# Gathered cumulative sum and projection: prefix sums and carries moved from two-tile groups to single 128-row tiles, with the PSUM ring and semaphore counts redone to match

A Trainium2 kernel in Tile, reviewed for correctness before it was run.

## The reference

~~~python
import numpy as np
def setup_inputs():
    B, S, N, D = (16, 4096, 2048, 512)
    return {'x': np.random.randn(B, S, D).astype(np.float32), 'indices': np.sort(np.stack([np.random.choice(S, N, replace=False) for _ in range(B)]), axis=1).astype(np.int64), 'w': np.random.randn(D, D).astype(np.float32)}
def reference(x, indices, w):
    B, S, D = x.shape
    N = indices.shape[1]
    b_idx = np.arange(B)[:, None]
    gathered = x[b_idx, indices, :].copy()
    cs = np.cumsum(gathered, axis=1)
    return np.matmul(cs, w).astype(np.float32)
import numpy as _np_drawn
_drawn = setup_inputs
def setup_inputs():
    _np_drawn.random.seed(137565180)
    return _drawn()
~~~

## The kernel before

This version deadlocked:

~~~text
DeadlockException: Deadlock detected!
simulate(): machine quiescent with 41 timeline(s) still parked — deadlock:
  core 0 I-110: parked on SemWait { wait: SyncWait { sync_type: semaphore, id: 148, ant_name: Some("s_e"), wait_mode: sem_ge_imm, wait_value: Some(1), wait_reg: None }, receive_overhead_ns: 0 }
  core 0 I-1310: parked on SemWait { wait: SyncWait { sync_type: semaphore, id: 145, ant_name: Some("s_a"), wait_mode: sem_ge_imm, wait_value: Some(2), wait_reg: None }, receive_overhead_ns: 11 }
  core 0 I-1702: parked on DeviceAcquire { device: Engine { engine: PE, component: WAIT_STAGE }, role: OTHER, parts: DeviceParts { mask: 65535, mode: 0 } }
  core 0 I-1702: parked on SemWait { wait: SyncWait { sync_type: semaphore, id: 146, ant_name: Some("s_d"), wait_mode: sem_ge_imm, wait_value: Some(2), wait_reg: None }, receive_overhead_ns: 29 }
  core 0 I-1703: parked on DeviceAcquire { device: Engine { engine: PE, component: WAIT_STAGE }, role: OTHER, parts: DeviceParts { mask: 65535, mode: 0 } }
  core 0 I-1704: parked on DeviceAcquire { device: Engine { engine: PE, component: WAIT_STAGE }, role: OTHER, parts: DeviceParts { mask: 65535, mode: 0 } }
  core 0 I-1705: parked on DeviceAcquire { device: Engine { engine: PE, component: WAIT_STAGE }, role: OTHER, parts: DeviceParts { mask: 65535, mode: 0 } }
  core 0 I-1706: parked on DeviceAcquire { device: Engine { engine: PE, component: WAIT_STAGE }, role: OTHER, parts: DeviceParts { mask: 65535, mode: 0 } }
[cut]
~~~

~~~python
from contextlib import ExitStack
import concourse.bass as bass
import concourse.tile as tile
from concourse import bass_utils, mybir
from concourse._compat import with_exitstack
P = 128
FP32 = mybir.dt.float32
FP16 = mybir.dt.float16
U32 = mybir.dt.uint32
class Lane:
    def __init__(self, eng):
        self.eng = eng
        self.seen = {}
    def need(self, sem, value):
        if value > 0 and self.seen.get(sem.num, 0) < value:
            self.eng.wait_ge(sem, value)
            self.seen[sem.num] = value
@with_exitstack
def kernel_body(
    ctx: ExitStack,
    tc: tile.TileContext,
    x: bass.AP,
    indices: bass.AP,
    w: bass.AP,
    out: bass.AP,
):
    nc = tc.nc
    B, S, D = x.shape
    N = indices.shape[1]
    R = 2
    Q = P // R
    DC = D // P
    NT = N // P
    T = B * NT
    G = T // R
    GB = NT // R
    KI = T // P
    FIRST = 2 * R
    NG = 16
    NH = 4
    NA = 2
    NB = 2
    NC = 4
    NO = 8
    AH = 2
    assert R == 2 and D == 512 and N % (R * P) == 0 and T % P == 0
    x_flat = x.rearrange("b s d -> (b s) d")
    const = ctx.enter_context(tc.tile_pool(name="const", bufs=1))
    ps = ctx.enter_context(tc.tile_pool(name="ps", bufs=1, space=bass.MemoryType.PSUM))
    idx_first = const.tile([P, FIRST, 2], U32)
    idx64 = const.tile([P, KI, 2 * P], U32)
    idxf = const.tile([P, KI, P], FP32)
    idxg = const.tile([P, KI, P], U32)
    w32 = const.tile([P, DC, D], FP32)
    w16 = const.tile([P, DC, D], FP16)
    ut = const.tile([P, R, P], FP16)
    ident = const.tile([P, P], FP32)
    zeros = const.tile([P, D], FP16)
    spare = const.tile([P, 1], FP16)
    g32 = [const.tile([P, R, D], FP32, name=f"g32_{i}") for i in range(NG // R)]
    g16 = [const.tile([P, R, D], FP16, name=f"g16_{i}") for i in range(NH)]
    cst = [const.tile([P, DC, R, P], FP16, name=f"cst{i}") for i in range(NC)]
    ob = [const.tile([P, R, D], FP32, name=f"ob{i}") for i in range(NO)]
    pa = [ps.tile([P, DC, R, P], FP32, name=f"pa{i}") for i in range(NA)]
    pb = [ps.tile([P, R, D], FP32, name=f"pb{i}") for i in range(NB)]
    ctx.enter_context(tc.tile_critical(no_gpsimd_drain=True))
    def sem(name):
        return tc.alloc_semaphore(name)
    s_z, s_ut, s_wc, s_if, s_pt, s_prep, s_c0, s_c1 = (
        sem(f"s_{n}") for n in ("z", "ut", "wc", "if", "pt", "prep", "c0", "c1")
    )
    s_first = [sem(f"s_first{k}") for k in range(2)]
    s_w = [sem(f"s_w{c}") for c in range(DC)]
    s_idx = [sem(f"s_idx{k}") for k in range(KI)]
    s_el = [sem(f"s_el{j}") for j in range(R)]
    s_ol = [sem(f"s_ol{j}") for j in range(R)]
    s_g = [sem(f"s_g{i}") for i in range(NG)]
    s_o = [sem(f"s_o{i}") for i in range(NO)]
    s_c = sem("s_c")
    s_a = sem("s_a")
    s_d = sem("s_d")
    s_b = sem("s_b")
    s_e = sem("s_e")
    pool, pe, dve, act, sp = (
        Lane(e) for e in (nc.gpsimd, nc.tensor, nc.vector, nc.scalar, nc.sync)
    )
    def gather(t):
        g, r = divmod(t, R)
        if g >= NG // R:
            pool.need(s_c0, R)
            pool.need(s_c, g - NG // R)
        if t < FIRST:
            pool.need(s_first[g], 16)
            ap = idx_first[:, t, 0:1]
        else:
            pool.need(s_prep, t // P + 1)
            ap = idxg[:, t // P, t % P : t % P + 1]
        nc.gpsimd.indirect_dma_start(
            out=g32[g % (NG // R)][:, r, :],
            out_offset=None,
            in_=x_flat,
            in_offset=bass.IndirectOffsetOnAxis(ap=ap, axis=0),
            element_offset=(t // NT) * S * D,
        ).then_inc(s_g[t % NG], 16)
    def cast(g):
        for t in range(R * g, R * g + R):
            act.need(s_g[t % NG], 16 * (t // NG + 1))
        nc.scalar.copy(out=g16[g % NH][:], in_=g32[g % (NG // R)][:]).then_inc(s_c, 1)
    def cast_tile(t, done):
        g, r = divmod(t, R)
        act.need(s_g[t % NG], 16 * (t // NG + 1))
        nc.scalar.copy(out=g16[g % NH][:, r], in_=g32[g % (NG // R)][:, r]).then_inc(done, 1)
    def sums(t):
        g, r = divmod(t, R)
        if g in (0, G - 1):
            pe.need(s_c1 if g else s_c0, r + 1)
        else:
            pe.need(s_c, g)
        pe.need(s_d, g - NA + 1)
        for c in range(DC):
            mm = nc.tensor.matmul(
                out=pa[g % NA][:, c] if r == 0 else pa[g % NA][:, c, :, Q:],
                lhsT=g16[g % NH][:, r, c * P : (c + 1) * P],
                rhs=ut[:] if r == 0 else ut[:, :, :Q],
                start=(r == 0 and c * R * P % D == 0),
                stop=(r == R - 1 and (c + 1) * R * P % D == 0),
            )
        if r == R - 1:
            mm.then_inc(s_a, 1)
    def carry(g):
        dve.need(s_a, g + 1)
        dst = cst[g % NC]
        if g % GB == 0:
            nc.vector.tensor_copy(out=dst[:], in_=pa[g % NA][:]).then_inc(s_d, 1)
            return
        last = cst[(g - 1) % NC][:, :, R - 1, P - 1 : P]
        dve.need(s_d, g)
        nc.vector.tensor_tensor(
            out=dst[:],
            in0=pa[g % NA][:],
            in1=last.unsqueeze(2).broadcast_to([P, DC, R, P]),
            op=mybir.AluOpType.add,
        ).then_inc(s_d, 1)
    def project(g, j):
        pe.need(s_d, min(g + 1 + j, G))
        for c in range(DC):
            mm = nc.tensor.matmul(
                out=pb[g % NB][:, j],
                lhsT=cst[g % NC][:, c, j, :],
                rhs=w16[:, c, :],
                start=(c == 0),
                stop=(c == DC - 1),
            )
        if j == R - 1 or g == G - 1:
            mm.then_inc(s_b, 1)
    def drain(g):
        act.need(s_b, g + 1)
        nc.scalar.copy(out=ob[g % NO][:], in_=pb[g % NB][:]).then_inc(s_e, 1)
    def store(g):
        b, h = divmod(g, GB)
        dst = out[b, h * R * P : (h + 1) * R * P, :].rearrange("(p j) d -> p j d", j=R)
        sp.need(s_e, g + 1)
        nc.sync.dma_start(out=dst, in_=ob[g % NO][:]).then_inc(s_o[g % NO], 16)
    def drain_last(j, lane, copy):
        g = G - 1
        lane.need(s_o[g % NO], 16 * (g // NO))
        lane.need(s_b, g + j + 1)
        copy(out=ob[g % NO][:, j], in_=pb[g % NB][:, j]).then_inc(s_el[j], 1)
    def store_last():
        b, h = divmod(G - 1, GB)
        dst = out[b, h * R * P : (h + 1) * R * P, :].rearrange("(p j) d -> p j d", j=R)
        for j in range(R):
            sp.need(s_el[j], 1)
            nc.sync.dma_start(out=dst[:, j], in_=ob[(G - 1) % NO][:, j]).then_inc(s_ol[j], 16)
    with nc.allow_non_contiguous_dma(reason="a few indices, one per partition"):
        for k, eng in enumerate((nc.sync, nc.scalar)):
            t = k * R
            eng.dma_start(
                out=idx_first[:, t : t + R, :],
                in_=indices[0, t * P : (t + R) * P]
                .bitcast(U32)
                .rearrange("(t p w) -> p t w", p=P, w=2),
            ).then_inc(s_first[k], 16)
    idx_rows = indices.bitcast(U32).rearrange("b (t q) -> (b t) q", q=2 * P)
    for k in range(KI):
        nc.sync.dma_start(
            out=idx64[:, k, :], in_=idx_rows[k * P : (k + 1) * P, :]
        ).then_inc(s_idx[k], 16)
    for c in range(DC):
        nc.sync.dma_start(out=w32[:, c, :], in_=w[c * P : (c + 1) * P, :]).then_inc(s_w[c], 16)
    for g in range(G - 1):
        store(g)
    store_last()
    for g in range(G - NO, G - 1):
        sp.need(s_o[g % NO], 16 * (g // NO + 1))
    for j in range(R):
        sp.need(s_ol[j], 16)
    nc.gpsimd.memset(ident[:], 1.0).then_inc(s_ut, 1)
    nc.gpsimd.memset(ut[:], 1.0).then_inc(s_ut, 1)
    pool.need(s_ut, 2)
    nc.gpsimd.affine_select(
        out=ident[:],
        in_=ident[:],
        compare_op=mybir.AluOpType.is_equal,
        fill=0.0,
        base=0,
        pattern=[[-1, P]],
        channel_multiplier=1,
    ).then_inc(s_ut, 1)
    nc.gpsimd.affine_select(
        out=ut[:],
        in_=ut[:],
        compare_op=mybir.AluOpType.is_ge,
        fill=0.0,
        base=0,
        pattern=[[1, R], [R, P]],
        channel_multiplier=-1,
    ).then_inc(s_ut, 1)
    for t in range(T):
        gather(t)
    nc.gpsimd.drain()
    def busy(n):
        pe.need(s_z, 1)
        for _ in range(n):
            nc.tensor.matmul(
                out=pb[NB - 1][:, R - 1], lhsT=zeros[:, :P], rhs=zeros[:], start=True, stop=True
            )
    nc.vector.memset(zeros[:], 0.0).then_inc(s_z, 1)
    for k in range(KI):
        dve.need(s_idx[k], 16)
        nc.vector.tensor_copy(out=idxf[:, k, :], in_=idx64[:, k, 0::2]).then_inc(s_if, 1)
    busy(9)
    for k in range(KI):
        pe.need(s_ut, 3)
        pe.need(s_if, k + 1)
        nc.tensor.transpose(
            out=pb[k % NB][:, 0, :P], in_=idxf[:, k, :], identity=ident[:]
        ).then_inc(s_pt, 1)
    busy(5)
    for k in range(KI):
        dve.need(s_pt, k + 1)
        nc.vector.tensor_copy(out=idxg[:, k, :], in_=pb[k % NB][:, 0, :P]).then_inc(s_prep, 1)
    for c in range(DC // 2, DC):
        dve.need(s_w[c], 16)
        nc.vector.tensor_copy(out=w16[:, c, :], in_=w32[:, c, :]).then_inc(s_wc, 1)
    for g in range(G):
        carry(g)
    drain_last(0, dve, nc.vector.tensor_copy)
    pe.need(s_ut, 4)
    for t in range(R):
        sums(t)
    pe.need(s_prep, KI)
    pe.need(s_wc, DC)
    for j in range(R):
        project(0, j)
        sums(R + j)
    for t in range(2 * R, R * (AH + 1)):
        sums(t)
    for g in range(1, G - AH - 1):
        for j in range(R):
            sums(R * (g + AH) + j)
            project(g, j)
    project(G - 3, 0)
    project(G - 3, 1)
    sums(T - 2)
    project(G - 2, 0)
    sums(T - 1)
    project(G - 2, 1)
    pe.need(s_e, G - NB)
    project(G - 1, 0)
    project(G - 1, 1)
    act.need(s_z, 1)
    nc.scalar.copy(out=spare[:], in_=zeros[:, :1])
    for c in range(DC // 2):
        act.need(s_w[c], 16)
        nc.scalar.copy(out=w16[:, c, :], in_=w32[:, c, :]).then_inc(s_wc, 1)
    for t in range(R):
        cast_tile(t, s_c0)
    for g in range(1, AH + 1):
        cast(g)
    for g in range(G - 1):
        act.need(s_o[g % NO], 16 * (g // NO))
        if g + AH + 1 < G - 1:
            cast(g + AH + 1)
        elif g + AH + 1 == G - 1:
            for t in range(T - R, T):
                cast_tile(t, s_c1)
        drain(g)
    drain_last(1, act, nc.scalar.copy)
_INS = ['x', 'indices', 'w']
_OUTS = [((16, 2048, 512), 'float32')]
def kernel(**inputs):
    import numpy as _np
    import concourse.bacc as _bacc
    import concourse.tile as _tile
    from concourse import mybir as _mybir
    from concourse.bass_utils import run_bass_kernel_spmd as _run
    nc = _bacc.Bacc("TRN2", target_bir_lowering=False, num_devices=1)
    arrays, args = {}, []
    for name in _INS:
        a = _np.ascontiguousarray(inputs[name])
        if a.dtype.kind in "iu":
            a = a.astype(_np.int64)
        arrays[f"in_{name}_dram"] = a
        args.append(nc.dram_tensor(f"in_{name}_dram", a.shape, _mybir.dt.from_np(a.dtype), kind="ExternalInput").ap())
    for i, (shape, dtype) in enumerate(_OUTS):
        dt = _mybir.dt.from_np(_np.dtype(dtype))
        args.append(nc.dram_tensor(f"out_{i}_dram", shape, dt, kind="ExternalOutput").ap())
    with _tile.TileContext(nc) as tc:
        kernel_body(tc, *args)
    r = _run(nc, [arrays], core_ids=[0])
    got = tuple(r.results[0][f"out_{i}_dram"] for i in range(len(_OUTS)))
    return got[0]
~~~

## The change

The kernel gathers rows of `x` by index, forms the running sum along each batch with triangular matmuls plus a carried last column, and multiplies by `w`, all under hand-placed semaphores. The new version closes one prefix sum per 128-row tile in a single PSUM bank and adds the carry per tile, so `s_a` and `s_d` count 256 tiles instead of 128 groups. `project(g, 1)` then waits only on the first tile of the next group, whose sums are already queued on PE. An extra wait on `s_e` is placed before the projections at the tail.

~~~diff
--- before.py
+++ after.py
@@ -37,14 +37,14 @@
     KI = T // P
     FIRST = 2 * R
     NG = 16
     NH = 4
-    NA = 2
+    NA = 4
     NB = 2
     NC = 4
     NO = 8
     AH = 2
-    assert R == 2 and D == 512 and N % (R * P) == 0 and T % P == 0
+    assert D == 512 and N % (R * P) == 0 and T % P == 0
     x_flat = x.rearrange("b s d -> (b s) d")
     const = ctx.enter_context(tc.tile_pool(name="const", bufs=1))
     ps = ctx.enter_context(tc.tile_pool(name="ps", bufs=1, space=bass.MemoryType.PSUM))
     idx_first = const.tile([P, FIRST, 2], U32)
@@ -52,17 +52,17 @@
     idxf = const.tile([P, KI, P], FP32)
     idxg = const.tile([P, KI, P], U32)
     w32 = const.tile([P, DC, D], FP32)
     w16 = const.tile([P, DC, D], FP16)
-    ut = const.tile([P, R, P], FP16)
+    ut = const.tile([P, R, Q], FP16)
     ident = const.tile([P, P], FP32)
     zeros = const.tile([P, D], FP16)
     spare = const.tile([P, 1], FP16)
     g32 = [const.tile([P, R, D], FP32, name=f"g32_{i}") for i in range(NG // R)]
     g16 = [const.tile([P, R, D], FP16, name=f"g16_{i}") for i in range(NH)]
     cst = [const.tile([P, DC, R, P], FP16, name=f"cst{i}") for i in range(NC)]
     ob = [const.tile([P, R, D], FP32, name=f"ob{i}") for i in range(NO)]
-    pa = [ps.tile([P, DC, R, P], FP32, name=f"pa{i}") for i in range(NA)]
+    pa = [ps.tile([P, DC, R, Q], FP32, name=f"pa{i}") for i in range(NA)]
     pb = [ps.tile([P, R, D], FP32, name=f"pb{i}") for i in range(NB)]
     ctx.enter_context(tc.tile_critical(no_gpsimd_drain=True))
     def sem(name):
         return tc.alloc_semaphore(name)
@@ -115,35 +115,36 @@
         if g in (0, G - 1):
             pe.need(s_c1 if g else s_c0, r + 1)
         else:
             pe.need(s_c, g)
-        pe.need(s_d, g - NA + 1)
+        pe.need(s_d, t - NA + 1)
         for c in range(DC):
             mm = nc.tensor.matmul(
-                out=pa[g % NA][:, c] if r == 0 else pa[g % NA][:, c, :, Q:],
+                out=pa[t % NA][:, c],
                 lhsT=g16[g % NH][:, r, c * P : (c + 1) * P],
-                rhs=ut[:] if r == 0 else ut[:, :, :Q],
-                start=(r == 0 and c * R * P % D == 0),
-                stop=(r == R - 1 and (c + 1) * R * P % D == 0),
+                rhs=ut[:],
+                start=(c == 0),
+                stop=(c == DC - 1),
             )
-        if r == R - 1:
-            mm.then_inc(s_a, 1)
-    def carry(g):
-        dve.need(s_a, g + 1)
-        dst = cst[g % NC]
-        if g % GB == 0:
-            nc.vector.tensor_copy(out=dst[:], in_=pa[g % NA][:]).then_inc(s_d, 1)
+        mm.then_inc(s_a, 1)
+    def carry(t):
+        g, r = divmod(t, R)
+        dve.need(s_a, t + 1)
+        dst = cst[g % NC][:, :, :, r * Q : (r + 1) * Q]
+        if t % NT == 0:
+            nc.vector.tensor_copy(out=dst, in_=pa[t % NA][:]).then_inc(s_d, 1)
             return
-        last = cst[(g - 1) % NC][:, :, R - 1, P - 1 : P]
-        dve.need(s_d, g)
+        e = (r - 1) % R
+        last = cst[(t - 1) // R % NC][:, :, R - 1, e * Q + Q - 1 : e * Q + Q]
+        dve.need(s_d, t)
         nc.vector.tensor_tensor(
-            out=dst[:],
-            in0=pa[g % NA][:],
-            in1=last.unsqueeze(2).broadcast_to([P, DC, R, P]),
+            out=dst,
+            in0=pa[t % NA][:],
+            in1=last.unsqueeze(2).broadcast_to([P, DC, R, Q]),
             op=mybir.AluOpType.add,
         ).then_inc(s_d, 1)
     def project(g, j):
-        pe.need(s_d, min(g + 1 + j, G))
+        pe.need(s_d, min(R * (g + 1) + j, T))
         for c in range(DC):
             mm = nc.tensor.matmul(
                 out=pb[g % NB][:, j],
                 lhsT=cst[g % NC][:, c, j, :],
@@ -212,9 +213,9 @@
         in_=ut[:],
         compare_op=mybir.AluOpType.is_ge,
         fill=0.0,
         base=0,
-        pattern=[[1, R], [R, P]],
+        pattern=[[1, R], [R, Q]],
         channel_multiplier=-1,
     ).then_inc(s_ut, 1)
     for t in range(T):
         gather(t)
@@ -242,10 +243,10 @@
         nc.vector.tensor_copy(out=idxg[:, k, :], in_=pb[k % NB][:, 0, :P]).then_inc(s_prep, 1)
     for c in range(DC // 2, DC):
         dve.need(s_w[c], 16)
         nc.vector.tensor_copy(out=w16[:, c, :], in_=w32[:, c, :]).then_inc(s_wc, 1)
-    for g in range(G):
-        carry(g)
+    for t in range(T):
+        carry(t)
     drain_last(0, dve, nc.vector.tensor_copy)
     pe.need(s_ut, 4)
     for t in range(R):
         sums(t)
@@ -259,8 +260,9 @@
     for g in range(1, G - AH - 1):
         for j in range(R):
             sums(R * (g + AH) + j)
             project(g, j)
+    pe.need(s_e, G - 2 - NB)
     project(G - 3, 0)
     project(G - 3, 1)
     sums(T - 2)
     project(G - 2, 0)
~~~

## The check

The check is the build for the chip, then a run in the instruction-level simulator with its race detector on. The run must end, and the outputs must be finite and agree with the reference within bounds. The ways it can end:

A. it passes
B. a data race: two accesses to the same memory (SBUF, PSUM or DRAM) that nothing orders, a PSUM bank conflict among them
C. a semaphore race: a wait that different increments can meet, or an increment or clear that is not ordered with a wait and can change what the wait sees
D. deadlock or hang: instructions wait on each other for ever, whether the build finds the cycle, the simulator stops, or the run times out
E. NaN or inf turns up in an output or on the way
F. wrong values: finite, but they differ from the reference by more than the check allows
G. a read of memory that was never written or still holds another tile's data, or an access out of bounds
H. the build refuses the kernel: no space, an operand or instruction that the hardware rules do not allow, or a check of the builder such as low-precision accumulation
I. the chip stops the program with an error

## The review, before the run

Constants: T=256, G=128, NT=16, Q=64, NA=4, NB=2, NC=4, NH=4, AH=2.

**Old deadlock.** `project(0, 1)` used to wait for a carry whose sums came later on PE. It now waits for `s_d` >= 3, which is `carry(2)`, and `sums(2)` is issued just before it. At the tail, `project(125, 1)` wants 253 and `sums(253)` is already issued. `project(126, 1)` wants 255 after `sums(255)`, and group 127 is clamped to 256. No cycle found.

**Layout.** `ut` keeps j + 2q - k >= 0, so column (j, q) is the prefix at row 2q+j. Tile r lands at p = r*64+q, matching `r * Q : (r + 1) * Q` and the store's `(p j)` view. The carry column is j=1, q=63 of the previous tile's half. Correct.

**PSUM space and bits.** Each `pa` is 4*2*64 fp32, exactly one bank. Four of them plus two 2-bank `pb` tiles fill 8 banks. `start=(c == 0)` clears the whole bank's written-bits, and the other three chunks then overwrite disjoint columns. The PSUM page of the Trainium skill allows this.

**`pa` reuse.** `pe.need(s_d, t - NA + 1)` means `carry(t-4)` is done. Safe.

**`cst` reuse.** `carry(t)` waits for `s_a` >= t+1. `sums(t)` follows `project(g-4, 1)` in PE order. Safe. The read of `last` is covered by `dve.need(s_d, t)`.

**`g16` reuse.** `cast(g+3)` follows `drain(g-1)`, which waits for `s_b` >= g. By then the sums of group g-1 are finished. Safe.

**Gather ring, `ob`, `s_g`, `s_o`.** Counts are unchanged and consistent. The last values are 256 for the gather slots and for output slots 0 to 6. `drain_last` waits for 240 on slot 7, which is store 119.

**Numerics.** Carries are rounded to fp16 fifteen times per batch. Magnitudes are in the tens to low hundreds, so relative error is near 1e-3 and overflow is remote.

**`pb` reuse, the place that deserves least trust.** `project(g)` overwrites `pb[g % 2]`, which `drain(g-2)` reads on ACT. `project` has no wait on `s_e`. In the main loop the order comes indirectly. `sums(2*(g+2))` waits for `s_c` >= g+2. `cast(g+2)` sits in ACT trip g-1, after `drain(g-2)`. That is exactly enough.

The tail breaks this spacing, because `project` no longer runs two groups behind the sums:

- `project(125)` needs `drain(123)`. The new `pe.need(s_e, G - 2 - NB)` waits for 124, which covers drains 0 to 123. Safe.
- `project(127)` needs `drain(125)`. `pe.need(s_e, G - NB)` waits for 126. Safe.
- `project(126)` needs `drain(124)`, that is `s_e` >= 125. No such wait exists.

Indirect paths for `project(126)`:

- `sums(254)` waits for `s_c1` >= 1, and `sums(255)` for `s_c1` >= 2. Both casts are in ACT trip g=124, where `cast_tile(254)` and `cast_tile(255)` come before `drain(124)`. They prove only `drain(123)`.
- `s_d` >= 254 and 255 come from DVE carries, which depend on PE and never on ACT's drains.

So nothing orders PE writing `pb[0]` for group 126 after ACT reading `pb[0]` for group 124.

The timing is also adverse. After `cast_tile(254)`, PE needs only four N=128 matmuls before it starts `project(126, 0)`. ACT must still wait for the last gather and cast 512 columns of tile 255 before it begins `drain(124)`. The overwrite can land before or during the read. The result would be a PSUM race, and wrong rows of group 124 if it went unreported.

A wait `pe.need(s_e, G - 1 - NB)` before `project(G - 2, 0)` would close it. It would not deadlock, since `drain(124)` needs `project(124, 1)`, the gathers and earlier stores, not `project(126)`.

Chances: A 6%, B 83%, C 2%, D 2%, E 1%, F 4%, G 1%, H 1%, I 0%.

Forecast: B.

## The result

The version failed with a data race.

~~~text
PsumBankConflict: PSUM bank conflict (core 0): Activation READ(pb0_99) and the earlier PE WRITE(pb0_99) both use PSUM bank 4, partitions 0-31, and nothing orders them: the earlier instruction is PE instruction #2048 and engine Activation is only synchronized with PE instructions through #2032. Two engines may not access one 2048-byte PSUM bank within the same 32-partition quadrant at the same time, reads included and whether or not their bytes overlap (here partitions 0-127 on PE and 0-127 on Activation): the bank is one single-ported RAM per partition and the hardware does not arbitrate. On trn2 the NEFF runs to completion and NRT reports TRAINIUM_NC_ERROR_TYPE_PSUM_COLLISION (NRT_EXEC_COMPLETED_WITH_ERR, code 1004), a colliding read can return corrupted data and a colliding Activation or DVE write is mostly dropped; measured for every pairing of a PE write, an Activation read or write and a DVE read or write in one block, clean across quadrants and across banks. Order the two with a semaphore wait, or put them on different banks. (neuron-cc's scheduler fences such pairs, in a pass concourse does not run; Tile serializes the accesses to each PSUM bank.)
Prior Instruction I-4481 :  PE Matmult out=[dt.float32@pb0_99_set:[[1024, 128], [1, 512]]] in=[dt.float16@w16_66_set+1536:[[2048, 128], [1, 512]], dt.float16@cst2_85_set+768:[[1024, 128], [1, 128]]] start_tensor_calc=False stop_tensor_calc=True tile_size=(128, 128) tile_position=(0, 0) 
Current Instruction I-5260 : ACT TensorCopy wait:S[s_b]>=125 out=[dt.float32@ob4_91_set:[[1024, 128], [1, 1024]]] in=[dt.float32@pb0_99_set:[[1024, 128], [1, 1024]]]  update:S[s_e]++1
~~~

## The repair

A later version passed the same check. Against the failing version:

~~~diff
--- before.py
+++ after.py
@@ -261,10 +261,11 @@
         for j in range(R):
             sums(R * (g + AH) + j)
             project(g, j)
-    pe.need(s_e, G - 2 - NB)
+    pe.need(s_e, G - NB - 2)
     project(G - 3, 0)
     project(G - 3, 1)
     sums(T - 2)
+    pe.need(s_e, G - NB - 1)
     project(G - 2, 0)
     sums(T - 1)
     project(G - 2, 1)
~~~

## Which parts matter

Each of these was run through the same check:

- only the part of the repair at lines 264 to 264 (from `pe.need(s_e, G - 2 - NB)`) of the failing version: failed with a data race, as before
- only the part of the repair at lines 268 to 268 (from `project(G - 2, 0)`) of the failing version: passed the check

## Why

The fault is a missing wait at the tail of PE's program. Nothing makes `project(126, 0)` wait until ACT has finished `drain(124)`, although both use `pb[0]`.

**The pair in the message.** The ACT instruction waits for `s_b` >= 125 and writes `ob4`. That is `drain(124)`, since it waits for g + 1 = 125 and 124 % 8 = 4. The PE instruction reads `w16` at offset 1536 and `cst2` at offset 768, with `stop_tensor_calc=True`. One chunk of `w16` is 512 elements, so c = 3. One chunk of `cst` is 256 elements, so 768 is c = 3 with j = 0. `cst2` and `pb0` fit g = 126, because 126 % 4 = 2 and 126 % 2 = 0.

**The instruction numbers agree.** Matmuls and transposes through `project(124, 1)` are 9 + 5 in `busy`, 2 transposes, 254 × 4 in `sums(0)` to `sums(253)`, and 125 × 8 in the projections. That makes 2032, the last PE instruction ACT has synchronized with through `s_b`. Then come `project(125, 0)`, `project(125, 1)`, `sums(254)` and `project(126, 0)`, four matmuls each, which ends at 2048.

**Why the main loop is ordered.** There, `sums(2*(g+2))` precedes `project(g, 0)` and waits for `s_c` >= g+2. ACT issues `cast(g+2)` in trip g-1, after `drain(g-2)`. The cast wait therefore also protects the `pb` slot.

**Why the tail is not.** Only `sums(254)` stands between `project(125, 1)` and `project(126, 0)`, and it waits for `s_c1` >= 1. ACT raises that with `cast_tile(254)` in trip 124, after `drain(123)` but before `drain(124)`. The line `pe.need(s_e, G - 2 - NB)` asks for 124, which also proves only drains 0 to 123. The `s_d` waits come from DVE carries, which have no wait on `s_e`; through the sums and the casts behind them they reach no drain later than `drain(123)`. PE may thus overwrite `pb[0]` before or while ACT reads group 124 out of it. The simulator met the PE write first and reported bank 4, the j = 0 half of `pb0` after four one-bank `pa` tiles.

**The repair.** `pe.need(s_e, G - NB - 1)` before `project(G - 2, 0)` waits for 125, which is the completion of `drain(124)`. `Lane` has recorded only 124, so a real wait is emitted. It supplies the missing order and so cures the fault. It adds no cycle: `drain(124)` needs `project(124, 1)`, the last casts and earlier stores, none of which depends on `project(126)`. This line alone passed the check.

Rewriting `G - 2 - NB` as `G - NB - 2` leaves the value at 124. That part alone failed as before and has nothing to do with the fault.

**Not settled.** The earlier version had the same tail without a wait for group 126, but it deadlocked first, so no run shows whether it would have raced there. No run removes the wait for 124; by the code, `project(125)` needs it. The log does not say whether the values ACT read were already those of group 126, since the checker stopped at the conflict.

## On a chip

The missing order is a hazard on a chip too. The PSUM page of the Trainium skill states that a TensorE write and a ScalarE read of one bank and quadrant at the same time raise a collision error and can return wrong data to the reader. By the code, a `project(126, 0)` that finishes entirely before the read would instead give `drain(124)` group 126's values in the j = 0 half, with no collision in that bank. Whether a chip would show either, and which, depends on timing that no run here shows.

## The review in hindsight

The forecast was right, and for the right instructions. The deciding step was to ask what `pb` reuse rests on, find that it rests on the place of a cast relative to a drain in ACT's program, and repeat that check where the loop ends: "They prove only `drain(123)`."

The review then ruled out the other indirect path, the `s_d` waits, by noting that DVE's carries depend on PE and never on ACT's drains. That holds for their own waits; through PE's sums and the casts they reach `drain(123)` at most, which leaves the conclusion as it was. It did not accept the added `pe.need(s_e, G - 2 - NB)` as cover for the whole tail. It evaluated the line to 124 and the later `pe.need(s_e, G - NB)` to 126, and set them against the needs of groups 125, 126 and 127 one by one.

The wait it proposed, `G - 1 - NB`, has the value of the line that passed, 125. Its statement that PE could overwrite "before or during the read" fits a report in which the PE write is the earlier access. No flaw that bears on the outcome appears. Its error estimate for the fp16 carries was not measured in any run shown, but the repaired version passed the check.

## What to carry to other kernels

When a buffer's reuse is protected only indirectly, by where another engine places a different instruction, write that chain out and check it again in the prologue and the tail, where the spacing between stages changes. For each write into a reused PSUM slot, compute the semaphore value that proves the previous reader is done and look for a wait, ahead of that write, that reaches it. A wait added for one tail trip need not cover the next one: here 124 covered group 125, and group 126 needed 125.
